# A change to a kernel

A Trainium2 kernel in Tile. Each change is traced through the code before it is run; then its result is given, and at the end why.

## The inputs

From the reference program:

~~~python
D_MODEL = 1024
BATCH = 1
SEQ = 1024
DEPTH = 1
CHUNK = 64
D_MIX = D_MODEL
NORM_EPS = 1e-5
GLA_HEADS = 4
GLA_WIDTH = 3 * D_MIX // 8
GLA_DV = GLA_WIDTH // GLA_HEADS
GLA_DK = GLA_DV // 2
GLA_GATE_RANK = 16
GLA_GATE_TEMP = 16.0
RET_HEADS = 4
RET_WIDTH = 3 * D_MIX // 8
RET_DV = RET_WIDTH // RET_HEADS
RET_DK = RET_DV // 2
ROPE_BASE = 10000.0
S5_WIDTH = D_MIX - GLA_WIDTH - RET_WIDTH
S5_GROUP_DIM = 16
S5_GROUPS = S5_WIDTH // S5_GROUP_DIM
S5_STATE = 64
N_EXPERTS = 32
TOP_K = 4
D_FF = D_MODEL
SWIGLU_LIMIT = 7.0
SWIGLU_ALPHA = 1.702
EXPERT_BLOCK = 128
IN_SIZES = (GLA_HEADS * GLA_DK, GLA_HEADS * GLA_DK, GLA_WIDTH, GLA_WIDTH, GLA_GATE_RANK,
            RET_HEADS * RET_DK, RET_HEADS * RET_DK, RET_WIDTH, RET_WIDTH, S5_WIDTH)
IN_COLS = sum(IN_SIZES)
kernel_name = 'hybrid_gla_retnet_s5_moe_adaln'
_first_inputs = setup_inputs
_narrow_inputs = setup_inputs
~~~

The reference program's inputs, by name, type and shape:

~~~text
x: float32 [1, 1024, 1024]
c: float32 [1, 1024]
norm1_w: float32 [1, 1024]
norm2_w: float32 [1, 1024]
w_mod: float32 [1, 1024, 6144]
b_mod: float32 [1, 6144]
w_in: float32 [1, 1024, 2576]
gla_w_a2: float32 [1, 16, 192]
gla_b_a: float32 [1, 192]
gla_norm_w: float32 [1, 384]
ret_norm_w: float32 [1, 384]
s5_a_re: float32 [1, 16, 64]
s5_a_im: float32 [1, 16, 64]
s5_log_dt: float32 [1, 16]
s5_b_re: float32 [1, 16, 64, 16]
s5_b_im: float32 [1, 16, 64, 16]
s5_c_re: float32 [1, 16, 16, 64]
s5_c_im: float32 [1, 16, 16, 64]
s5_d: float32 [1, 256]
s5_w_glu: float32 [1, 256, 256]
s5_b_glu: float32 [1, 256]
w_out: float32 [1, 1024, 1024]
router_w: float32 [1, 1024, 32]
router_b: float32 [1, 32]
w_up: float32 [1, 32, 1024, 2048]
b_up: float32 [1, 32, 2048]
w_down: float32 [1, 32, 1024, 1024]
b_down: float32 [1, 32, 1024]
final_norm_w: float32 [1024]
~~~

## The kernel

This version passes the check below. Parts that the changes do not touch are left out, as marked.

~~~python
import math
from contextlib import ExitStack
import numpy as np
import concourse.bass as bass
import concourse.tile as tile
from concourse import mybir
from concourse.bass import ds
from concourse._compat import with_exitstack
F32 = mybir.dt.float32
F16 = mybir.dt.float16
I32 = mybir.dt.int32
U32 = mybir.dt.uint32
AF = mybir.ActivationFunctionType
OP = mybir.AluOpType
AX = mybir.AxisListType
D = 1024
T = 1024
NT = T // 128
EPS = 1e-5
SW = 256.0
SX = 4.0
UN = 1.0 / (SW * SX)
GH, DK, DV = 4, 48, 96
# ... lines 24 to 27 left out
NE = 32
TOPK = 4
STRIDE = 1152
SG, SP, SH, SL = 16, 64, 16, 8
SN = T // SL
CAPS = [210, 192, 182, 174, 168, 164, 160, 158, 154, 150, 148, 146, 142, 140, 138, 136,
# ... lines 34 to 36 left out
ORDER = [r for q in range(15) for r in (29 - q, q)] + [30, 31]
BANKS = {"j": 2, "g": 3, "s": 2, "o": 1}
CST = {}
def _constants():
    cols = {}
    parts = []
    at = 0
    def add(name, a):
        nonlocal at
# ... lines 46 to 49 left out
        cols[name] = (at, a.shape[1])
        at += a.shape[1]
        parts.append(a)
# ... lines 53 to 63 left out
    CST["first"] = at
# ... lines 65 to 76 left out
    add("thr", (np.array(CAPS)[:, None] + 128 * np.arange(8)[None, :]).reshape(1, -1))
# ... lines 78 to 84 left out
def _rope():
# ... lines 86 to 91 left out
    ks = np.tile(1.0 / dec, (NT, 1))[:, :, None] * DK ** -0.5
    both = []
    for f in (np.cos(ang), np.sin(ang)):
        both.append(np.concatenate([f[:, None, :] * qs, f[:, None, :] * ks], axis=1).reshape(T, 192))
# ... lines 96 to 102 left out
def build(ctx, tc, A, out, dbg=None):
    nc = tc.nc
    V, S, G, PE, SY = nc.vector, nc.scalar, nc.gpsimd, nc.tensor, nc.sync
    dbg = dbg or {}
    MULT, ADD, SUB, MIN, MAX = OP.mult, OP.add, OP.subtract, OP.min, OP.max
# ... lines 108 to 111 left out
    def pst(shape=(128, 512), dt=F32, tag="g"):
        return ps.tile(list(shape), dt, name=f"ps_{tag}", bufs=BANKS[tag])
# ... lines 114 to 116 left out
    SY.dma_start(C[:, 0:W0], A["consts"][:, 0:W0])
# ... lines 118 to 138 left out
    idtab = dram.tile([NE * STRIDE, 2], I32, name="idtab")
# ... lines 140 to 145 left out
    def split(hi, lo, src, scale):
        S.activation(hi, src, AF.Copy, scale=scale)
        V.scalar_tensor_tensor(lo, src, scale, hi, op0=MULT, op1=SUB)
# ... lines 149 to 164 left out
    w_mod, w_in, w_out, xs_in = A["w_mod"][0], A["w_in"][0], A["w_out"][0], A["x"][0]
# ... lines 166 to 171 left out
    def load_next(n=1):
        for _ in range(n):
            if blocks:
                src, k, cols, nk = blocks.pop(0)
                w = early.pop(0) if early and len(staged_w) >= 4 else wst.tile([128, 1152], F32, name="wst")
                width = sum(c1 - c0 for c0, c1 in cols)
                w3 = w[:, 0:nk * width].rearrange("p (k n) -> p k n", k=nk)
                at = 0
                for c0, c1 in cols:
                    SY.dma_start(w3[:, :, at:at + c1 - c0],
                                 src[k * 128:(k + nk) * 128, c0:c1].rearrange("(k p) n -> p k n", p=128))
                    at += c1 - c0
                staged_w.append(w)
    def want(src, *cols, nk=1):
        blocks.extend((src, k, cols, nk) for k in range(0, 8, nk))
# ... lines 187 to 189 left out
    want(w_in, (C_SU, C_SU + 256), (C_GA, C_GA + 16), nk=4)
    want(w_in, (0, GLA_COLS))
    for k in range(8):
        blocks.append((w_in, k, ((C_RQ, C_RQ + RET_COLS),), 1))
        blocks.append((w_mod, k, ((2048, 3072),), 1))
    want(w_mod, (3072, 4096))
    for k in OUT_ORDER:
        blocks.append((w_out, k, ((0, D),), 1))
    want(w_mod, (4096, 5120))
    want(w_mod, (5120, 6144))
    def small(name, shape=(128, SG)):
        return s5p.tile(list(shape), F32, name=name)
    def temp(name, shape=(128, SG)):
        return s5t.tile(list(shape), F32, name=name)
    NV = 72
    vrow = temp("vrow", [NV, 128])
    for r0, src in ((0, A["b_mod"]), (48, A["c"]), (56, A["norm1_w"]), (64, A["norm2_w"])):
        n = src.shape[1] // 128
        SY.dma_start(vrow[r0:r0 + n, :], src.rearrange("o (k p) -> (o k) p", p=128))
# ... lines 209 to 217 left out
    for q, nm in enumerate(("s5_a_re", "s5_a_im")):
        G.dma_start(nat[:, q], A[nm][0][:, None, :].to_broadcast([16, 2, SP]))
    dt = temp("dt")
    G.dma_start(dt, row_bcast(A["s5_log_dt"][0], SG))
# ... lines 222 to 236 left out
    G.dma_start(wa2[0:16, :], A["gla_w_a2"][0])
    G.dma_start(wa2[16:17, :], A["gla_b_a"])
    def load_rest():
        br, bi = (A[n][0].rearrange("g p h -> p g h") for n in ("s5_b_re", "s5_b_im"))
        for t, r, b in ((X1, 0, br), (X1, 64, bi), (X2, 0, bi), (X2, 64, br)):
            SY.dma_start(t[r:r + 64], b)
        for fl in range(2):
            for q in range(2):
                SY.dma_start(cn[:, :, fl, q, :], A[("s5_c_re", "s5_c_im")[q ^ fl]][0].rearrange(
                    "(m g) h p -> (g h) m p", m=2))
        SY.dma_start(b2, A["s5_b_glu"].rearrange("o (m p) -> (o m) p", p=128))
        SY.dma_start(drow.rearrange("p g h -> p (g h)"), row_bcast(A["s5_d"][0], 256, 16))
        yield
        SY.dma_start(C[:, W0:W], A["consts"][:, W0:W])
        yield
        SY.dma_start(wglu, A["s5_w_glu"][0].rearrange("(k p) n -> p k n", p=128))
        nb = STRIDE // 128
# ... lines 254 to 267 left out
    S.activation(cond, vec[:, 48:56], AF.Exp, scale=-1.0)
    V.tensor_scalar(cond, cond, 1.0, None, op0=ADD)
# ... lines 270 to 311 left out
    def mod_block(b):
        ac = pBc["pB"].tile([128, 1024], F32, name="ac")
        G.memset(ac, 0.0)
        SY.dma_start(ac[0:1, :], A["b_mod"][0:1, b * 1024:(b + 1) * 1024])
# ... lines 316 to 320 left out
    def mod_rows(ac):
        for q in range(2):
            p = pst(tag="og"[q])
            PE.matmul(p, ones, ac[:, q * 512:(q + 1) * 512], start=True, stop=True)
            yield slice(q * 512, (q + 1) * 512), p
# ... lines 326 to 333 left out
    def precise_exp(x, name, shape):
        k, q = temp(name + "k", shape), temp(name + "q", shape)
        V.tensor_scalar(x, x, -87.0, 88.0, op0=MAX, op1=MIN)
# ... lines 337 to 339 left out
        V.tensor_scalar(k, k, MAGIC, None, op0=SUB)
# ... lines 341 to 353 left out
        e = s5t.tile(list(shape), I32, name=name + "e")
        V.tensor_scalar(e, k, 127.0, float(2 ** 23), op0=ADD, op1=MULT)
        yield
        V.tensor_tensor(x, q, e.bitcast(F32), op=MULT)
# ... lines 358 to 367 left out
        V.tensor_tensor(dt, dt, dtm, op=MULT)
# ... lines 369 to 380 left out
        V.tensor_tensor(LM, LM, LMm, op=MULT)
# ... lines 382 to 384 left out
    def s5_turn():
# ... lines 386 to 390 left out
        V.tensor_scalar(kk, kk, MAGIC, None, op0=SUB)
# ... lines 392 to 399 left out
        V.tensor_scalar(th, yy, 1536.0, None, op0=ADD)
        yield
        V.tensor_scalar(th, th, 1536.0, None, op0=SUB)
        yield
        V.tensor_tensor(tl, yy, th, op=SUB)
# ... lines 405 to 410 left out
        V.tensor_tensor(xm, bm(th), mv, op=MULT)
        yield
        V.tensor_scalar(x2m, xm, MAGIC, None, op0=ADD)
        yield
        V.tensor_scalar(x2m, x2m, MAGIC, None, op0=SUB)
        yield
        V.tensor_tensor(xm, xm, x2m, op=SUB)
        yield
        V.tensor_tensor(x2m, bm(tl), mv, op=MULT)
        yield
        V.tensor_tensor(xm, xm, x2m, op=ADD)
# ... lines 422 to 424 left out
        V.tensor_tensor(x2m, xm, xm, op=MULT)
# ... lines 426 to 435 left out
        V.scalar_tensor_tensor(sn1, sn1, 1.0, xm, op0=ADD, op1=MULT)
        yield
        V.tensor_scalar(cs1, cs1, 1.0, None, op0=ADD)
# ... lines 439 to 452 left out
    def s5_tables(b, B):
        sn1, cs1 = turn["s"], turn["c"]
        gs = slice(4 * b, 4 * b + 4)
        def over(x, lo, n):
            y = x[:, gs, lo:lo + n]
            return (y[:, :, None, :] if n == 16 else y[:, :, :, None]).to_broadcast([128, 4, 8, 16])
        cb, sb, ca, sa = over(cs1, 9, 16), over(sn1, 9, 16), over(cs1, 25, 8), over(sn1, 25, 8)
        for nm, pairs, op in (("cos", ((cb, ca), (sb, sa)), SUB), ("sin", ((sb, ca), (cb, sa)), ADD)):
            t = s5w.tile([128, 512], F32, name=nm)
# ... lines 462 to 467 left out
            B[nm] = t
    def s5_weights():
        are, aim = lam[:, 0, :], lam[:, 1, :]
        den, t16, fr, fi, nr = (temp(n) for n in ("den", "t16", "fr", "fi", "nr"))
        V.tensor_tensor(den, are, are, op=MULT)
        V.tensor_tensor(t16, aim, aim, op=MULT)
        V.tensor_tensor(den, den, t16, op=ADD)
# ... lines 475 to 480 left out
        V.tensor_tensor(fr, nr, are, op=MULT)
        V.tensor_tensor(t16, ni, aim, op=MULT)
        V.tensor_tensor(fi, ni, are, op=MULT)
        V.tensor_tensor(tb2, nr, aim, op=MULT)
        yield
        V.tensor_tensor(fr, fr, t16, op=ADD)
        V.tensor_tensor(fi, fi, tb2, op=SUB)
        V.tensor_tensor(fr, fr, den, op=MULT)
        V.tensor_tensor(fi, fi, den, op=MULT)
# ... lines 490 to 494 left out
        V.tensor_tensor(bb, X1, b16(fr), op=MULT)
        V.tensor_tensor(bp, X1, b16(fi), op=MULT)
        yield
        V.tensor_tensor(tb, X2, b16(fi), op=MULT)
        V.tensor_tensor(bb, bb, tb, op=ADD)
        yield
        V.tensor_tensor(tb, X2, b16(fr), op=MULT)
        V.tensor_tensor(bp, bp, tb, op=SUB)
# ... lines 503 to 530 left out
    def transpose16(src, dst, eng, tag):
        p = pst((128, 1024), F16, tag)
        for k in range(8):
            PE.transpose(p[:, k * 128:(k + 1) * 128], src[:, k * 128:(k + 1) * 128], id16)
# ... lines 535 to 543 left out
        S.activation(junk, x, AF.Square, accum_out=ss)
# ... lines 545 to 550 left out
    def n1_norm(i):
        if i < NT:
            xr, r = sums.pop(i)
            S.activation(xr, xt[i], AF.Copy, scale=r)
# ... lines 555 to 561 left out
    def n1_scale(i):
        if i < NT:
            hd = hds[i] = p1.tile([128, 8, 128], F32, name="hd")
            for q, p in enumerate(hp.pop(i)):
                if i:
                    ks = slice(4 * q, 4 * q + 4)
                    V.tensor_tensor(hd[:, ks], p.rearrange("p (k t) -> p k t", k=4),
                                    ab1[:, 0, ks, None].to_broadcast([128, 4, 128]), op=MULT)
                    G.tensor_tensor(hd[:, ks], hd[:, ks], ab1[:, 1, ks, None].to_broadcast([128, 4, 128]), op=ADD)
# ... lines 571 to 575 left out
    def n1_split(i, eng=G, parts=1):
        if i < NT:
            hd = hds.pop(i)
            hT = ht1[i] = p1.tile([128, 2, 8, 128], F16, name="hTa", bufs=3)
            for q in range(parts):
                ks = slice(q * 8 // parts, (q + 1) * 8 // parts)
                S.copy(hT[:, 0, ks], hd[:, ks])
                eng.tensor_tensor(hT[:, 1, ks], hd[:, ks], hT[:, 0, ks], op=SUB)
# ... lines 584 to 586 left out
    def n1_proj(i, mid=lambda: None):
# ... lines 588 to 593 left out
        S.activation(gaT[0:16, :], z[0:16, 256:384], AF.Copy, scale=UN)
        mid()
        p = pst(tag="j")
        for m in range(2):
            for k in range(8):
                ms = slice(m * 128, (m + 1) * 128)
                mm3(p[:, ms], wsu[:, 0, k, ms], wsu[:, 1, k, ms], hT[:, 0, k, :], hT[:, 1, k, :],
                    m == 0 and k == 0, m == 1 and k == 7)
        PE.matmul(z[:, 0:192], gaT[0:17, :], wa2, start=True, stop=True)
        S.activation(suT[:, :, :, 16 * i:16 * i + 16].rearrange("p m l n -> p m n l"),
                     p[:, 0:256].rearrange("p (m n l) -> p m n l", m=2, l=SL), AF.Copy, scale=UN)
# ... lines 605 to 609 left out
        S.activation(e, e, AF.Exp, scale=-1.0)
        S.activation(e, e, AF.Ln, bias=1.0)
        zp[i] = z, e
    def n1_decay(i):
        if i >= 0:
            z, e = zp.pop(i)
            V.scalar_tensor_tensor(laA[:, i, :, 0:DK], z[:, 0:192].rearrange("p (h d) -> p h d", h=4), 0.0,
                                   e.rearrange("p (h d) -> p h d", h=4), op0=MIN, op1=SUB)
    def split_next(hi, lo, n):
        split(hi, lo, staged_w.pop(0)[:, :n], SW)
        load_next()
    hTs = {}
    def load_hT(i, key=None):
        if i < NT:
            t = front.tile([128, 2, 8, 128], F16, name="hTb", bufs=2)
            SY.dma_start(t.rearrange("p s k t -> p (s k t)"), hT_d[i])
            hTs[i if key is None else key] = t
    def proj_group(hT, w, c0, c1, mid, tag="j"):
        p = pst(tag=tag)
        for k in range(8):
            if k == 4:
                mid()
            PE.matmul(p[:, :c1 - c0], hT[:, 0, k, :], w[:, 0, k, c0:c1], start=k == 0, stop=False,
                      skip_group_check=True)
            PE.matmul(p[:, :c1 - c0], hT[:, 0, k, :], w[:, 1, k, c0:c1], start=False, stop=False,
                      skip_group_check=True)
            PE.matmul(p[:, :c1 - c0], hT[:, 1, k, :], w[:, 0, k, c0:c1], start=False, stop=k == 7,
                      skip_group_check=True)
        return p[:, :c1 - c0]
# ... lines 639 to 662 left out
    for k in (0, 4):
        w = staged_w.pop(0)[:, :1088]
        hi, lo = (wsu[:, q, k:k + 4, :].rearrange("p k n -> p (k n)") for q in range(2))
        S.activation(w, w, AF.Copy, scale=SW)
        S.activation(hi, w, AF.Copy)
        G.tensor_tensor(lo, w, hi, op=SUB)
# ... lines 669 to 714 left out
    s5w = s5c.enter_context(tc.tile_pool(name="s5w", bufs=2))
    p2c = ExitStack()
    p2 = p2c.enter_context(tc.tile_pool(name="p2", bufs=2, side="right"))
    glaT = front.tile([128, 2, 3, T], F16, name="glaT")
    s5T = front.tile([128, 2, 2, T], F16, name="s5T")
    def silu_gate(pool, p, nw):
        e = pool.tile([128, 384], F32, name="ge", bufs=1)
        S.activation(e, p, AF.Tanh, scale=0.5 * UN)
        g = pool.tile([128, 384], F32, name="gx")
        V.scalar_tensor_tensor(g, e, 1.0, p, op0=ADD, op1=MULT)
# ... lines 725 to 739 left out
        G.tensor_tensor(r, r, mhalf, op=OP.pow)
        return mv, r
    def head_norm(pool, o, gate, mv, r, center):
        y = pool.tile([128, 4, DV], F32, name="yh")
        o4 = o.rearrange("p (h v) -> p h v", h=4)
        if center:
            for h in range(4):
                V.tensor_scalar(y[:, h, :], o4[:, h, :], mv[:, h, 0:1], r[:, h:h + 1], op0=SUB, op1=MULT)
# ... lines 748 to 750 left out
        V.tensor_tensor(yf, yf, gate, op=MULT)
# ... lines 752 to 754 left out
    def head_turn(hh, dst):
# ... lines 756 to 759 left out
        S.activation(dst, p[:, 0:768].rearrange("p (q k t) -> p q k t", q=2, k=3), AF.Copy)
    def update_state(Sn, So, P, dec):
        for h in range(4):
            a, r = h // 2, h % 2
            rs, vs_ = slice(64 * r, 64 * r + 64), slice(96 * r, 96 * r + 96)
            dec(Sn[rs, a, vs_], So[rs, a, vs_], P[rs, a * 192 + 96 * r:a * 192 + 96 * r + 96], a, rs, h)
    def persist(pool, name, shape, n=2, eng=None):
        r = []
        for q in range(n):
            t = pool.tile(list(shape), F32, name=f"{name}{q}", bufs=1)
            (eng or G).memset(t, 0.0)
            r.append(t)
        return r
    mask4 = gmask[:, None, :].to_broadcast([128, 4, 128])
    U = s5w.tile([128, SG, SN], F32, name="U", bufs=1)
    TPs = [s5w.tile([128, 4, 128], F32, name=f"TP{q}", bufs=1) for q in range(2)]
    def s5_products(b, B):
        gs = slice(4 * b, 4 * b + 4)
# ... lines 778 to 787 left out
        V.tensor_tensor(INJ, INJ, tg, op=SUB)
# ... lines 789 to 798 left out
        G.tensor_tensor(GE, GE, tg, op=ADD)
# ... lines 800 to 808 left out
        V.tensor_tensor(KS[:, :, 0:16], KS[:, :, 0:16], drow[:, gs, :], op=ADD)
# ... lines 810 to 815 left out
    def s5_scan(b, B):
        gs = slice(4 * b, 4 * b + 4)
        GE, injT = B["GE"], B["injT"]
        p = pst(tag="s")
        for q in range(4):
            PE.matmul(p[:, q * 128:(q + 1) * 128], injT[:, q, :], U[:, 4 * b + q, :],
# ... lines 822 to 829 left out
        V.tensor_tensor(v1, p2_, sinb, op=MULT)
        G.tensor_tensor(vs, vs, cosb, op=MULT)
        yield
        V.tensor_tensor(v1, v1, vs, op=ADD)
        xs = s5w.tile([128, 512], F32, name="xs", bufs=1)
        for q in range(4):
            sl = slice(q * 128, (q + 1) * 128)
# ... lines 837 to 843 left out
        V.tensor_tensor(v2, p3_, sinb, op=MULT)
        G.tensor_tensor(xs, xs, cosb, op=MULT)
        yield
        V.tensor_tensor(xs, xs, v2, op=SUB)
# ... lines 848 to 850 left out
        for q in range(4):
            PE.matmul(p4[:, q * 128:(q + 1) * 128], TP[:, q, :], U[:, 4 * b + q, :],
# ... lines 853 to 862 left out
    def s5_gate():
        yT = s5w.tile([128, SG, SN], F32, name="U", bufs=1).rearrange("p (m l) n -> p m l n", m=2)
        for m in range(2):
            SY.dma_start(yT[:, m], y_d[m * 128:(m + 1) * 128])
        for _ in range(6):
            yield
        dump("yT", yT.rearrange("p m l n -> p (m l n)"))
        gls = []
        def gate_in(q):
            yf = yT[:, q // 2].rearrange("p l n -> p (l n)")[:, (q % 2) * 512:(q % 2) * 512 + 512]
# ... lines 873 to 875 left out
            gls.append((gl, yf))
        def gate_out():
            gl, yf = gls.pop(0)
            S.activation(gl, gl, AF.Tanh, scale=0.044715 * math.sqrt(2.0 / math.pi))
# ... lines 880 to 888 left out
        for m in range(2):
            for hf in range(2):
                ls = slice(hf * 4, hf * 4 + 4)
                p = pst(tag="s")
                for k in range(2):
                    PE.matmul(p, wglu[:, k, m * 128:(m + 1) * 128],
                              yT[:, k, ls, :].rearrange("p l n -> p (l n)"), start=k == 0, stop=k == 1)
                e = s5w.tile([128, 512], F32, name="vs")
                S.activation(e, p, AF.Tanh, bias=bgl[:, m:m + 1], scale=0.25)
                yield
                V.scalar_tensor_tensor(e, e, 1.0, yT[:, m, ls, :].rearrange("p l n -> p (l n)"), op0=ADD, op1=MULT)
                er = e.rearrange("p (l n) -> p n l", l=4)
                dsts = [s5T[:, q, m, :].rearrange("p (n l) -> p n l", l=SL)[:, :, ls] for q in range(2)]
                S.activation(dsts[0], er, AF.Copy, scale=0.25 * SX)
                V.scalar_tensor_tensor(dsts[1], er, 0.25 * SX, dsts[0], op0=MULT, op1=SUB)
# ... lines 904 to 921 left out
    q1s, k1s, kes, mxs = (persist(p2, n, [128, 4, 64]) for n in ("q1", "k1", "ke", "mx"))
# ... lines 923 to 927 left out
    L = {}
    def pr(t, a, rs=slice(0, 128)):
        return t[rs, 2 * a:2 * a + 2, :].rearrange("p h d -> p (h d)")
    def gla_decay(i):
        g = L[i] = {}
# ... lines 933 to 944 left out
        es = g["es"] = p2.tile([128, 4 * DK + 2], F32, name="es")
        S.activation(en.rearrange("p h d -> p (h d)"), c1[:, 0:192], AF.Exp, scale=-1.0 / 16)
        S.activation(ex.rearrange("p q h d -> p (q h d)"), c1[:, 0:384], AF.Exp, scale=1.0 / 16)
        S.activation(es, c2[:, 0:194], AF.Exp, scale=1.0 / 16)
    def gla_qk(i, mid):
        u, g = i % 2, L[i]
# ... lines 951 to 955 left out
        es4 = g["es"][:, 0:192].rearrange("p (h d) -> p h d", h=4)
# ... lines 957 to 961 left out
    def gla_gate(i, mid):
        p = gpj.pop("g") if i == 0 else proj_group(hTs[i], wA, C_GG, C_GA, mid)
        L[i]["gate"] = silu_gate(p2, p, gnw)
    def gla_v(i, mid):
        p = gpj.pop("v") if i == 0 else proj_group(hTs[i], wA, C_GV, C_GG, mid)
        v = L[i]["v"] = p2.tile([128, 384], F32, name="v")
        S.activation(v, p, AF.Copy, scale=UN)
    def gla_turn(i):
        u, g = i % 2, L[i]
        tk, tq = pst(tag="o"), pst()
        tk3 = tk[:, 0:384].rearrange("p (a b t) -> p a b t", a=2, b=3)
        for a in range(2):
            PE.transpose(tk3[:, a, 0:3:2, :], pr(k1s[u], a), ident)
            PE.transpose(tk3[:, a, 1, :], pr(mxs[u], a, slice(0, 64)), ident[0:64, 0:64])
        for a in range(2):
            PE.transpose(tq[:, a * 192:a * 192 + 128], pr(q1s[u], a), ident)
            PE.transpose(tq[:, a * 192 + 128:a * 192 + 192], pr(mxs[u], a, slice(64, 128)), ident[64:128, 64:128])
# ... lines 979 to 981 left out
        for r in range(2):
            rs = slice(64 * r, 64 * r + 64)
# ... lines 984 to 986 left out
    def gla_scores(i):
        u, kT, qbd = i % 2, L[i]["kT"], qbds[i % 2]
# ... lines 989 to 1004 left out
    def outer(ks, v):
        P = pst()
        for a in range(2):
            PE.matmul(P[:, a * 192:a * 192 + 192], ks(a), v[:, a * 192:a * 192 + 192], start=a == 0,
                      stop=a == 1, skip_group_check=True)
        return P
    def gla_out(i):
        u, g = i % 2, L[i]
        So, Sn = Sg[u], Sg[1 - u]
        if i + 1 < NT:
            P = outer(lambda a: pr(kes[u], a), g["v"])
            es = g["es"]
            update_state(Sn, So, P, lambda o_, s_, p_, a, rs, h: V.scalar_tensor_tensor(
                o_, s_, es[rs, 192 + a:193 + a], p_, op0=MULT, op1=ADD))
        attend(g, g["q2T"], So, scs[u], g["v"])
        g["mv"], g["r"] = head_stats(p2, g["o"][:, 0:384], False)
    def gla_norm(i):
        g = L[i]
        g["hh"] = head_norm(p2, g["o"][:, 0:384], g["gate"], g["mv"], g["r"], False)
    def gla_end(i):
        head_turn(L[i]["hh"], glaT[:, :, :, i * 128:(i + 1) * 128])
    pBc = {}
    def open_ret():
# ... lines 1028 to 1036 left out
        SY.dma_start(pBc["rope"].rearrange("p c h d -> p (c h d)"), A["rope"][0:128].rearrange("t c d -> t (c d)"))
    def ret_rope(i, p, rope):
# ... lines 1039 to 1045 left out
        V.tensor_tensor(qk[:, :, 0:24], m[:, 0, :, 0, :], m[:, 1, :, 1, :], op=SUB)
        V.tensor_tensor(qk[:, :, 24:48], m[:, 1, :, 0, :], m[:, 0, :, 1, :], op=ADD)
    def weights2():
# ... lines 1049 to 1059 left out
        for sl, p in mod_rows(ac):
            S.activation(pBc["g1s"][:, sl], p, AF.Copy, scale=UN)
# ... lines 1062 to 1065 left out
        for sl, p in mod_rows(ac):
            S.activation(pBc["sh2"][:, sl], p, AF.Copy, scale=SX)
            yield
    G.dma_start(gnw, row_bcast(A["gla_norm_w"][0], 384))
    for l in range(SL):
        r = SL - 1 - l
        SY.dma_start(U[16 * r:16 * r + 16], su_d[:, l, :].rearrange("(g h) n -> h g n", h=SH))
# ... lines 1073 to 1148 left out
    def load_rope(i):
        if i < NT:
            R[i] = {"rope": p3.tile([128, 2, 8, 24], F32, name="rope")}
            SY.dma_start(R[i]["rope"].rearrange("p c h d -> p (c h d)"),
                         A["rope"][i * 128:(i + 1) * 128].rearrange("t c d -> t (c d)"))
    R[0] = {}
    SY.dma_start(rnw, row_bcast(A["ret_norm_w"][0], 384))
    load_rope(1)
    SY.dma_start(rw, A["router_w"][0].rearrange("(k p) e -> p k e", p=128))
    SY.dma_start(rb, row_bcast(A["router_b"][0], NE))
# ... lines 1159 to 1162 left out
    def ret_gate(i, mid, p=None):
        R[i]["gate"] = silu_gate(p3, proj_group(hTs[i], wB, 768, 1152, mid) if p is None else p, rnw)
    def ret_v(i, mid, p=None):
        p = proj_group(hTs[i], wB, 384, 768, mid) if p is None else p
        v = R[i]["v"] = p3.tile([128, 384], F32, name="vr")
        S.activation(v, p, AF.Copy, scale=UN)
    def ret_turn(i):
# ... lines 1170 to 1175 left out
        for r in range(2):
            rs = slice(64 * r, 64 * r + 64)
# ... lines 1178 to 1196 left out
    def ret_norm(i):
        g = R[i]
        g["hh"] = head_norm(p3, g["o"][:, 0:384], g["gate"], g["mv"], g["r"], True)
# ... lines 1200 to 1202 left out
    def mix(op, src, k, kk_, sl, first, last):
        hi, lo = src[:, 0, k, sl], src[:, 1, k, sl]
        for q in range(2):
            cs = slice(q * 512, (q + 1) * 512)
            PE.matmul(op[q], hi, wO[:, 0, kk_, cs], start=first, stop=False, skip_group_check=True)
            PE.matmul(op[q], hi, wO[:, 1, kk_, cs], start=False, stop=False, skip_group_check=True)
        for q in range(2):
            cs = slice(q * 512, (q + 1) * 512)
            PE.matmul(op[q], lo, wO[:, 0, kk_, cs], start=False, stop=last, skip_group_check=True)
    def out_a(i, tag="s", mid=lambda: None):
        g = O[i]
        sl = slice(i * 128, (i + 1) * 128)
# ... lines 1215 to 1220 left out
    def out_mm(i):
        g, rT = O[i], R[i]["rT"]
        for q in range(2):
            cs = slice(q * 512, (q + 1) * 512)
# ... lines 1225 to 1228 left out
    def out_last(i, mid):
# ... lines 1230 to 1234 left out
        cols = [slice(q * 512, (q + 1) * 512) for q in range(2)]
        for q, cs in enumerate(cols):
# ... lines 1237 to 1248 left out
        for cs in cols:
            V.tensor_tensor(hl[:, 1, cs], u[:, cs], hl[:, 0, cs], op=SUB)
# ... lines 1251 to 1254 left out
    def out_b(i):
        g = O[i]
        sl = slice(i * 128, (i + 1) * 128)
        for k in range(3):
            mix(g["op"], R[i]["rT"], k, 3 + k, slice(0, 128), False, k == 2)
        x1 = g["x1"] = p3.tile([128, D], F32, name="x1")
        for q in range(2):
            cs = slice(q * 512, (q + 1) * 512)
# ... lines 1263 to 1268 left out
    def out_norm(i, parts=0):
# ... lines 1270 to 1277 left out
        cols = [slice(q * D // max(parts, 1), (q + 1) * D // max(parts, 1)) for q in range(max(parts, 1))]
# ... lines 1279 to 1282 left out
        for cs in cols:
            eng.tensor_tensor(hl[:, 1, cs], hd[:, cs], hl[:, 0, cs], op=SUB)
# ... lines 1285 to 1298 left out
    def out_route(i, tag="o"):
# ... lines 1300 to 1310 left out
        V.max(out=m8, in_=lg)
        V.max_index(out=i8, in_max=m8, in_values=lg)
        sm = g["sm"] = p3.tile([128, 16], F32, name="sm")
        V.tensor_scalar(sm[:, 8:9], m8[:, 0:1], -1.0, None, op0=MULT)
        S.activation(sm[:, 0:4], m8[:, 0:4], AF.Exp, bias=sm[:, 8:9], accum_out=sm[:, 9:10])
# ... lines 1316 to 1320 left out
        with nc.allow_low_precision(reason="counts up to 4"):
# ... lines 1322 to 1326 left out
    def out_place(i):
# ... lines 1328 to 1332 left out
        V.tensor_tensor(cnt_h, cnt_h, m16, op=ADD)
# ... lines 1334 to 1336 left out
        V.scalar_tensor_tensor(dest, sm[:, 4:8], float(STRIDE), sm[:, 10:14], op0=MULT, op1=ADD)
        for k in range(TOPK):
# ... lines 1339 to 1341 left out
            for s in scattered:
                tc.declare_no_dep(st.ins, s.ins, reason="every choice has a row of its own")
            scattered.append(st)
    def weights3():
        SY.dma_start(a2, row_bcast(A["norm2_w"][0], D))
# ... lines 1347 to 1448 left out
    mc = mctx.enter_context(tc.tile_pool(name="mc", bufs=1))
    stg = mctx.enter_context(tc.tile_pool(name="stg", bufs=NSTG))
    whl = mctx.enter_context(tc.tile_pool(name="whl", bufs=LOOK + 1))
    mx = mctx.enter_context(tc.tile_pool(name="mx", bufs=2))
    def tpt(shape=(128, 512), dt=F32):
        return tpp.tile(list(shape), dt, name="tp")
    SS = SW * SX
    SA = 16.0
    with tc.manual_schedule():
        bf = mc.tile([NE, 3 * D], F32, name="bf")
        SY.dma_start(bf[:, 0:2 * D], A["b_up"][0])
        SY.dma_start(bf[:, 2 * D:3 * D], A["b_down"][0])
# ... lines 1461 to 1471 left out
        V.tensor_tensor(r1, r1, r2, op=ADD)
        rank = mc.tile([NE, 1], F32, name="rank")
        V.tensor_reduce(rank, r1, op=ADD, axis=AX.X)
# ... lines 1475 to 1485 left out
        nbf = mc.tile([1, NE, 8], F32, name="nbf")
        V.tensor_tensor(nbf, ordf[:, NE:2 * NE, None].to_broadcast([1, NE, 8]),
                        cc("thr", 1).rearrange("p (r j) -> p r j", j=8), op=OP.is_gt)
        tot = mc.tile([1, 1], F32, name="tot")
        V.tensor_reduce(tot, nbf.rearrange("p r j -> p (r j)"), op=ADD, axis=AX.X)
        nbi = mc.tile([1, 1], I32, name="nbi")
        V.tensor_copy(nbi, tot)
        BALL = mc.tile([128, NE, 24], F32, name="BALL")
        g2s = mc.tile([128, 8], F32, name="g2s")
        V.tensor_scalar(g2s, g2c, 1.0 / (SW * SA), None, op0=MULT)
        fw = mc.tile([128, D], F32, name="fw")
    def bias_low(q):
        cs = slice(q * D, (q + 1) * D)
        G.tensor_tensor(bhl[:, 1, cs], bf[:, cs], bhl[:, 0, cs], op=SUB)
    def bias_table(g):
        p = tpt()
        for q in range(12):
            m = g * 12 + q
            for z in range(2):
                PE.matmul(p[:, q * NE:(q + 1) * NE], bhl[:, z, m * 128:(m + 1) * 128], P16,
                          start=q == 0 and z == 0, stop=q == 11 and z == 1, skip_group_check=True)
        for q0 in (0, 4, 8):
            m0 = g * 12 + q0
            dst = BALL[:, :, m0:m0 + 4].rearrange("p r m -> p m r")
            src = p[:, q0 * NE:(q0 + 4) * NE].rearrange("p (m r) -> p m r", m=4)
            if m0 < 8:
                V.tensor_scalar(dst, src, SS, None, op0=MULT)
            elif m0 < 16:
                V.tensor_scalar(dst, src, SS, SS, op0=MULT, op1=ADD)
            else:
                V.tensor_tensor(dst, src, g2c[:, m0 - 16:m0 - 12, None].to_broadcast([128, 4, NE]), op=MULT)
    w_up, w_down = A["w_up"][0], A["w_down"][0]
    class Expert:
        def __init__(self, n, e, row, bias, q):
            self.n, self.get_e, self.get_row, self.bias, self.q = n, e, row, bias, q
            self.eid = None
# ... lines 1522 to 1533 stand in the diff
            row = self.get_row(q)
            for j, (r0, c) in enumerate(self.rows):
                t = mx.tile([c, 2], I32, name=f"ids{j}", bufs=5)
                ld = q.dma_start(t, idtab[ds(row + r0, c), :])
                for s in after:
                    tc.add_manual_dep(ld.ins, s.ins.name, mybir.DependencyInfo(mybir.DependencyClass.Sync, mybir.DependencyReason.DATA),
                                      reason="every entry of the table")
                self.ids.append(t)
        def gather(self):
            self.xr = []
            for j, (r0, c) in enumerate(self.rows):
                x = mx.tile([c, 2 * D], F16, name=f"xr{j}", bufs=2)
                G.indirect_dma_start(out=x, out_offset=None, in_=h2s[:, :],
                                     in_offset=bass.IndirectOffsetOnAxis(ap=self.ids[j][:, 0:1], axis=0))
                self.xr.append(x)
            self.xT = mx.tile([128, 16, self.n], F16, name="xT")
        def turn_x(self):
            def piece(j, q):
                r0, c = self.rows[j]
                p = tpt((128, 8, c), F16)
                for k in range(8):
                    kk_ = q * 8 + k
                    PE.transpose(p[:, k, :], self.xr[j][:, kk_ * 128:(kk_ + 1) * 128], id16[0:c, 0:c])
                S.copy(self.xT[:, q * 8:q * 8 + 8, r0:r0 + c], p)
            return [(0 + 2 * j + q, lambda j=j, q=q: piece(j, q)) for j in range(len(self.rows)) for q in range(2)]
# ... lines 1559 to 1586 stand in the diff
            b = m // self.x.per
            o = (m % self.x.per) * n
            return self.ac[:, b, o:o + n]
        def matmul(self, k, h, l):
            x = self.x
            if self.ac is None:
                self.ac = acp.tile([128, 3, 512], F32, name="ac")
            if self.kind == "D":
                xh, xl = x.aT[:, 0, k, :], x.aT[:, 1, k, :]
            else:
                xh, xl = x.xT[:, k, :], x.xT[:, 8 + k, :]
            for m in range(self.nm):
                o = (k % self.nk * self.nm + m) * 128
                ms = slice(o, o + 128)
                dst = self.loc(m)
                PE.matmul(dst, h[:, ms], xh, start=k == 0 and m % x.per == 0, stop=False, skip_group_check=True)
# ... lines 1603 to 1639 stand in the diff
                x.yT = mx.tile([128, 8, x.n], F32, name="yT", bufs=1)
            def evac(q):
                for i, m in enumerate(self.ms):
                    b = i // x.per
                    if b // 2 != q:
                        continue
                    S.activation(x.yT[:, m, :], self.loc(i), AF.Identity, scale=g2s[:, m:m + 1], bias=x.bias(16 + m))
            ps_ = [(q, lambda q=q: evac(q)) for q in range(2)]
            if self.ms[-1] != 7:
                return ps_
            yr = {}
            def rows(j, q):
                r0, c = x.rows[j]
                if q == 0:
                    yr[j] = mx.tile([c, D], F32, name=f"yr{j}", bufs=1)
                y = yr[j]
                p = tpt()
                for m in range(4):
                    PE.transpose(p[0:c, m * 128:(m + 1) * 128], x.yT[:, q * 4 + m, r0:r0 + c], ident)
                S.activation(y[:, q * 512:(q + 1) * 512], p[0:c, :], AF.Copy, scale=x.ids[j][:, 1:2].bitcast(F32))
                if q == 1:
                    G.indirect_dma_start(out=acc_d[:, :],
                                         out_offset=bass.IndirectOffsetOnAxis(ap=x.ids[j][:, 0:1], axis=0),
                                         in_=y, in_offset=None, compute_op=ADD)
            if x.final:
                return ps_ + [(3, lambda: x.final(x))]
            return ps_ + [(3 + 2 * j + q, lambda j=j, q=q: rows(j, q)) for j in range(len(x.rows)) for q in range(2)]
    def split_w(w):
        h = whl.tile([128, 1024], F16, name="wh")
        l = whl.tile([128, 1024], F16, name="wl")
        S.activation(h, w, AF.Copy, scale=SW)
        V.scalar_tensor_tensor(l, w, SW, h, op0=MULT, op1=SUB)
        return h, l
    def run_phases(seq, extra_tasks, look, nst, first=(), ahead=None):
        steps = [(pi, k) for pi in range(len(seq)) for k in range(0, 8, seq[pi].nk)]
        n = len(steps)
        staged, halves = {}, {}
        def do_dma(s):
            if s < n:
                pi, k = steps[s]
                staged[s] = seq[pi].dma(k)
        def do_split(s):
            if s < n:
                halves[s] = split_w(staged.pop(s))
        ahead = ahead or (lambda left: look)
        nxt = look
        for s in range(min(n, look + nst)):
            do_dma(s)
            if s >= nst:
                do_split(s - nst)
            for at, t in first:
                if s - nst == at:
                    t()
        for s, (pi, k) in enumerate(steps):
            if k == 0:
                tasks = (seq[pi - 1].epilogue() if pi else []) + extra_tasks.get(pi, [])
            h, l = halves.pop(s)
            for q in range(k, k + seq[pi].nk):
                for slot, t in tasks:
                    if slot == q:
                        t()
                seq[pi].matmul(q, h, l)
            while nxt <= s + ahead(n - s):
                do_split(nxt)
                nxt += 1
            do_dma(s + look + nst)
        for _, t in seq[-1].epilogue():
            t()
    def make(r):
        def load(eng):
            return eng.value_load(ordi[0:1, r:r + 1], min_val=0, max_val=NE - 1)
        return Expert(CAPS[r], lambda: load(SY), lambda q: load(q) * STRIDE, lambda m: BALL[:, r, m:m + 1], G)
    class FinalNorm:
        def __init__(self):
            self.x, self.r = {}, {}
        def load(self, i):
            x = self.x[i] = stg.tile([128, D], F32, name="wf")
            SY.dma_start(x, acc_d[i * 128:(i + 1) * 128, :])
        def square(self, i):
            junk = mx.tile([128, D], F32, name="yr1", bufs=1)
            ss = mx.tile([128, 1], F32, name="fs", bufs=NT)
            S.activation(junk, self.x[i], AF.Square, accum_out=ss)
            G.tensor_scalar(ss, ss, 1.0 / D, EPS, op0=MULT, op1=ADD)
            G.tensor_tensor(ss, ss, mhalf[:, 0:1], op=OP.pow)
            self.r[i] = ss
        def store(self, i):
            x = self.x[i]
            V.scalar_tensor_tensor(x, x, self.r[i], fw, op0=MULT, op1=MULT)
            SY.dma_start(out[i * 128:(i + 1) * 128, :], x)
    class LastRows:
        def gather(self, x):
            c = x.n
            self.x = stg.tile([128, D], F32, name="wf")[0:c, :]
            G.indirect_dma_start(out=self.x, out_offset=None, in_=acc_d[:, :],
                                 in_offset=bass.IndirectOffsetOnAxis(ap=x.ids[0][:, 0:1], axis=0))
        def finish(self, x):
            c = x.n
            ids = x.ids[0]
            z = stg.tile([128, D], F32, name="wf")[0:c, :]
            junk = mx.tile([128, D], F32, name="yr1", bufs=1)
            y = self.y = mx.tile([c, D], F32, name="ly", bufs=1)
            ss = mx.tile([128, 2], F32, name="ls", bufs=1)[0:c, :]
            for q in range(2):
                p = tpt()
                cs = slice(q * 512, (q + 1) * 512)
                for m in range(4):
                    PE.transpose(p[0:c, m * 128:(m + 1) * 128], x.yT[:, q * 4 + m, :], ident)
# ... lines 1747 to 1751 left out
            for q in range(2):
                cs = slice(q * 512, (q + 1) * 512)
# ... lines 1754 to 1756 left out
    with tc.manual_schedule():
        ex = [make(r) for r in ORDER]
# ... lines 1759 to 1766 left out
        for j, x in enumerate(ex):
            if j + 1 < NE:
                nx = ex[j + 1]
                extra_tasks.setdefault(len(seq) - 1 if j else 0, []).append((0 if j else 3, nx.gather))
            if j + 2 < NE:
                extra_tasks.setdefault(len(seq), []).append((5, ex[j + 2].load_ids))
            seq += x.phases("A")
            if j + 1 < NE:
                extra_tasks.setdefault(len(seq) - 1 if j else len(seq), []).append(nx)
# ... lines 1776 to 1778 left out
        extra_tasks.setdefault(2, []).append((4, lambda: SY.dma_start(fw, row_bcast(A["final_norm_w"], D))))
        extra_tasks.setdefault(len(seq) - 1, []).extend([(7, lambda i=i: fin.load(i)) for i in range(NT)] + [(7, lambda: last.gather(ex[-1]))])
# ... lines 1781 to 1789 left out
        ex[-1].final = finish
        extra_tasks = {k: [t for z in v for t in (z.turn_x() if isinstance(z, Expert) else [z])]
# ... lines 1792 to 1794 left out
    with tc.If(over > 0):
        G.indirect_dma_start(out=acc_d[:, :], out_offset=bass.IndirectOffsetOnAxis(ap=ex[-1].ids[0][:, 0:1], axis=0),
                             in_=last.y, in_offset=None)
        bias_d = dram.tile([NE, 128, 24], F32, name="bias_d")
        for r in range(NE):
            SY.dma_start(bias_d[r], BALL[:, r, :])
        val = mc.tile([1, 4, 256], F32, name="oval")
        v8 = [val[:, q, :].rearrange("p (r j) -> p r j", j=8) for q in range(4)]
        V.tensor_tensor_scan(val[:, 0, :], ones[0:1, 0:1].to_broadcast([1, 256]),
                             nbf.rearrange("p r j -> p (r j)"), 0.0, op0=MULT, op1=ADD)
        V.tensor_tensor(val[:, 0, :], val[:, 0, :], nbf.rearrange("p r j -> p (r j)"), op=MULT)
        V.tensor_copy(v8[1], ordf[:, 0:NE, None].to_broadcast([1, NE, 8]))
        V.scalar_tensor_tensor(v8[2], v8[1], float(STRIDE), cc("thr", 1).rearrange("p (r j) -> p r j", j=8),
                               op0=MULT, op1=ADD)
        V.tensor_copy(v8[3], cc("iota", 1)[:, 0:NE, None].to_broadcast([1, NE, 8]))
        vb = mc.tile([64, 4, 256], F32, name="ovb")
        for q in range(4):
            p = tpt()
            PE.matmul(p[0:64, 0:256], ones[0:1, 0:64], val[:, q, :], start=True, stop=True)
            V.tensor_copy(vb[:, q, :], p[0:64, 0:256])
        V.tensor_scalar(vb[:, 0, :], vb[:, 0, :], -1.0, cc("pcol", 64), op0=ADD, op1=OP.is_equal)
        oc = mc.tile([64, 3], F32, name="ocol")
        ol = mc.tile([1, 3, 64], I32, name="olist")
        p = tpt()
        for q in range(3):
            V.tensor_tensor(vb[:, q + 1, :], vb[:, q + 1, :], vb[:, 0, :], op=MULT)
            V.tensor_reduce(oc[:, q:q + 1], vb[:, q + 1, :], op=ADD, axis=AX.X)
            PE.transpose(p[0:1, q * 64:(q + 1) * 64], oc[:, q:q + 1], ident[0:64, 0:64])
        V.tensor_copy(ol.rearrange("p q s -> p (q s)"), p[0:1, 0:192])
        with tc.For_i(0, over, 1) as bi:
            e = SY.value_load(ol[0:1, 0, ds(bi, 1)], min_val=0, max_val=NE - 1)
            row = SY.value_load(ol[0:1, 1, ds(bi, 1)], min_val=0, max_val=(NE - 1) * STRIDE + T)
            ri = SY.value_load(ol[0:1, 2, ds(bi, 1)], min_val=0, max_val=NE - 1)
            bt = mx.tile([128, 24], F32, name="bt", bufs=1)
            SY.dma_start(bt, bias_d[ds(ri, 1)].rearrange("o p m -> (o p) m"))
            x = Expert(128, lambda: e, lambda q: row, lambda m: bt[:, m:m + 1], SY)
            x.load_ids()
            x.gather()
            for _, t in x.turn_x():
                t()
            run_phases(x.phases("A") + x.phases("B") + x.phases("D"), {}, 3, 2)
            fin = FinalNorm()
            for i in range(NT):
                fin.load(i)
                fin.square(i)
                fin.store(i)
    mctx.close()
_INS = ['x', 'c', 'norm1_w', 'norm2_w', 'w_mod', 'b_mod', 'w_in', 'gla_w_a2', 'gla_b_a', 'gla_norm_w', 'ret_norm_w',
        's5_a_re', 's5_a_im', 's5_log_dt', 's5_b_re', 's5_b_im', 's5_c_re', 's5_c_im', 's5_d', 's5_w_glu', 's5_b_glu',
        'w_out', 'router_w', 'router_b', 'w_up', 'b_up', 'w_down', 'b_down', 'final_norm_w']
def extra():
    return {"consts": _CARR, "rope": _RARR}
def kernel(**inputs):
    import concourse.bacc as bacc
    from concourse.bass_utils import run_bass_kernel_spmd
    nc = bacc.Bacc("TRN2", target_bir_lowering=False, num_devices=1)
    arrays, aps = {}, {}
    for name, a in [(n, inputs[n]) for n in _INS] + list(extra().items()):
        a = np.ascontiguousarray(a)
        arrays[f"in_{name}_dram"] = a
        aps[name] = nc.dram_tensor(f"in_{name}_dram", a.shape, mybir.dt.from_np(a.dtype), kind="ExternalInput").ap()
    out = nc.dram_tensor("out_0_dram", (T + 128, D), F32, kind="ExternalOutput").ap()
    with tile.TileContext(nc) as tc:
        build(tc, aps, out)
    r = run_bass_kernel_spmd(nc, [arrays], core_ids=[0])
    return r.results[0]["out_0_dram"][0:T].reshape(1, T, D)
~~~

## The check

Each version is built for the chip and then run in the instruction-level simulator with its race detector on. The run must end, and the outputs must be finite and agree with the reference within bounds. A version can fail by a data race, a semaphore race, a deadlock, NaN or inf, wrong values, a read of memory that it has not written, or a refusal by the build. The simulator fills memory that was never written with NaN and refuses most reads of bytes that still belong to an earlier tile. Tile gives a tile its slot at its first write; tiles of one tag take their slots in the order in which the code first writes them, while other ready work may be reordered; a deadlock over slots is found when the kernel is built. The race detector takes semaphore waits and drains, with what follows from them, as order. Queue order serves between TensorE's matmuls and transposes, except in the row-tile case below; on another engine it does not order a compute instruction's write after an earlier compute instruction's read, whatever the distance. It also counts as data races, when nothing orders them, two engines on one PSUM bank and 32-partition quadrant, reads included; two matmuls from different row tiles of one tiling mode into one bank and quadrant; and two Pool instructions in which different Q7 cores both read or both write the same 16 partitions, the cores being counted from each operand's start partition. A wait on an engine's compute instruction covers its earlier compute instructions. Most reads of SBUF or PSUM bytes last written under another tensor's name are refused, padding included.

## Change 1, to the kernel above

~~~diff
--- before.py
+++ after.py
@@ -1522,12 +1522,14 @@
             self.rows = [(0, min(n, 128))] + ([(128, n - 128)] if n > 128 else [])
             self.per = 512 // n
             if 3 * self.per >= 8:
-                self.up = [[0, 1, 2, 3], [4, 5, 6, 7]]
-                self.down = [list(range(8))]
+                every = list(range(8))
+                self.up = [[("G", every)], [("L", every)]]
+                self.down = [every]
             else:
-                self.up = [[0, 1], [2, 3], [4, 5], [6, 7]]
-                self.down = [[0, 1, 2, 3], [4, 5, 6, 7]]
-            self.aT = self.yT = self.final = None
+                lo, hi = [0, 1, 2, 3], [4, 5, 6, 7]
+                self.up = [[("G", lo), ("L", lo)], [("G", hi), ("L", hi)]]
+                self.down = [lo, hi]
+            self.aT = self.yT = self.glu = self.final = None
         def load_ids(self, after=(), q=None):
             self.ids = []
             q = q or self.q
@@ -1559,28 +1561,21 @@
         def phases(self, which):
             if which == "D":
                 return [Phase(self, "D", m) for m in self.down]
-            h = len(self.up) // 2
-            return [Phase(self, "U", m) for m in (self.up[:h] if which == "A" else self.up[h:])]
+            return [Phase(self, kind, m) for kind, m in self.up["AB".index(which)]]
     class Phase:
         def __init__(self, x, kind, ms):
             self.x, self.kind, self.ms = x, kind, ms
-            self.nm = len(ms) * (2 if kind == "U" else 1)
+            self.nm = len(ms)
             self.nk = 8 // self.nm
             self.ac = None
         def dma(self, k):
             x, f, nk = self.x, len(self.ms) * 128, self.nk
             if x.eid is None:
                 x.eid = x.get_e()
-            c0 = self.ms[0] * 128
+            c0 = self.ms[0] * 128 + (D if self.kind == "L" else 0)
             w = stg.tile([128, 1024], F32, name="wf")
-            ks = slice(k * 128, (k + nk) * 128)
-            if self.kind == "D":
-                src = w_down[ds(x.eid, 1), ks, c0:c0 + f].rearrange("o (k p) n -> (o p) k n", p=128)
-                SY.dma_start(w.rearrange("p (k n) -> p k n", k=nk), src)
-            else:
-                for q in range(nk):
-                    src = w_up[ds(x.eid, 1), (k + q) * 128:(k + q + 1) * 128, :].rearrange("o p (f n) -> (o p) f n", f=2)
-                    SY.dma_start(w[:, q * 2 * f:(q + 1) * 2 * f].rearrange("p (f n) -> p f n", f=2), src[:, :, c0:c0 + f])
+            src = (w_down if self.kind == "D" else w_up)[ds(x.eid, 1), k * 128:(k + nk) * 128, c0:c0 + f]
+            SY.dma_start(w.rearrange("p (k n) -> p k n", k=nk), src.rearrange("o (k p) n -> (o p) k n", p=128))
             return w
         def loc(self, m):
             n = self.x.n
@@ -1603,37 +1598,49 @@
                 PE.matmul(dst, h[:, ms], xl, start=False, stop=False, skip_group_check=True)
                 PE.matmul(dst, l[:, ms], xh, start=False, stop=k == 7, skip_group_check=True)
         def epilogue(self):
-            return self.act_pieces() if self.kind == "U" else self.y_pieces()
-        def act_pieces(self):
-            x, nf = self.x, len(self.ms)
-            n = x.n
+            return {"G": self.glu_pieces, "L": self.lin_pieces, "D": self.y_pieces}[self.kind]()
+        def halves(self):
+            return [(i, self.ms[i:i + self.nm // 2]) for i in range(0, self.nm, self.nm // 2)]
+        def glu_pieces(self):
+            x, n = self.x, self.x.n
+            def clamp(i, ms):
+                if i == 0:
+                    x.glu = mx.tile([128, self.nm, n], F32, name="eg", bufs=1)
+                for q, m in enumerate(ms):
+                    V.tensor_scalar(x.glu[:, i + q, :], self.loc(i + q), x.bias(m), 7.0 * SS, op0=ADD, op1=MIN)
+            def gate(i, ms):
+                g = x.glu[:, i:i + len(ms)].rearrange("p m n -> p (m n)")
+                s = mx.tile([128, len(ms) * n], F32, name="es", bufs=1)
+                S.activation(s, g, AF.Sigmoid, scale=1.702 / SS)
+                G.tensor_tensor(g, g, s, op=MULT)
+            out = []
+            for q, (i, ms) in enumerate(self.halves()):
+                out += [(q, lambda i=i, ms=ms: clamp(i, ms)), (1 + 2 * q, lambda i=i, ms=ms: gate(i, ms))]
+            return sorted(out, key=lambda t: t[0])
+        def lin_pieces(self):
+            x, n = self.x, self.x.n
             if x.aT is None:
                 x.aT = mx.tile([128, 2, 8, n], F16, name="aT")
-            f0 = self.ms[0]
             t = {}
-            def flat(z):
-                return z.rearrange("p m n -> p (m n)")
-            def glu():
-                g = t["g"] = mx.tile([128, nf, n], F32, name="eg")
-                for m in range(nf):
-                    V.tensor_scalar(g[:, m, :], self.loc(m), x.bias(f0 + m), 7.0 * SS, op0=ADD, op1=MIN)
-            def lin():
-                ln = t["l"] = mx.tile([128, nf, n], F32, name="el")
-                for m in range(nf):
-                    V.tensor_scalar(ln[:, m, :], self.loc(nf + m), x.bias(8 + f0 + m), 8.0 * SS, op0=ADD, op1=MIN)
-            def sig():
-                t["s"] = mx.tile([128, nf, n], F32, name="es", bufs=1)
-                S.activation(flat(t["s"]), flat(t["g"]), AF.Sigmoid, scale=1.702 / SS)
-            def gs():
-                G.tensor_tensor(flat(t["g"]), flat(t["g"]), flat(t["s"]), op=MULT)
-            def prod():
-                V.scalar_tensor_tensor(flat(t["l"]), flat(t["l"]), -6.0 * SS, flat(t["g"]), op0=MAX, op1=MULT)
-            def high():
-                S.activation(flat(x.aT[:, 0, f0:f0 + nf, :]), flat(t["l"]), AF.Copy, scale=SA / (SS * SS))
-            def low():
-                V.scalar_tensor_tensor(flat(x.aT[:, 1, f0:f0 + nf, :]), flat(t["l"]), SA / (SS * SS),
-                                       flat(x.aT[:, 0, f0:f0 + nf, :]), op0=MULT, op1=SUB)
-            return [(0, glu), (1, sig), (1, lin), (2, gs), (3, prod), (4, high), (4, low)]
+            def lin(i, ms):
+                t[i] = mx.tile([128, len(ms), n], F32, name="el")
+                for q, m in enumerate(ms):
+                    V.tensor_scalar(t[i][:, q, :], self.loc(i + q), x.bias(8 + m), 8.0 * SS, op0=ADD, op1=MIN)
+                t[i] = t[i].rearrange("p m n -> p (m n)")
+            def prod(i, ms):
+                V.scalar_tensor_tensor(t[i], t[i], -6.0 * SS, x.glu[:, i:i + len(ms)].rearrange("p m n -> p (m n)"),
+                                       op0=MAX, op1=MULT)
+            def part(q, ms):
+                return x.aT[:, q, ms[0]:ms[0] + len(ms), :].rearrange("p m n -> p (m n)")
+            def high(i, ms):
+                S.activation(part(0, ms), t[i], AF.Copy, scale=SA / (SS * SS))
+            def low(i, ms):
+                V.scalar_tensor_tensor(part(1, ms), t[i], SA / (SS * SS), part(0, ms), op0=MULT, op1=SUB)
+            out = []
+            for q, (i, ms) in enumerate(self.halves()):
+                for at, f in ((0, lin), (1, prod), (2, high), (2, low)):
+                    out.append((q + at, lambda i=i, ms=ms, f=f: f(i, ms)))
+            return sorted(out, key=lambda t: t[0])
         def y_pieces(self):
             x = self.x
             if x.yT is None:
~~~

### Trace

1. The diff in order.
 - `Expert.__init__`: `self.up` becomes lists of `(kind, ms)`. Experts with `3 * per >= 8` get one "G" and one "L" phase over all 8 column blocks; the others get G lo, L lo, G hi, L hi. `glu` is added.
 - `phases`: A and B index `self.up`.
 - `Phase.__init__` and `dma`: `nm = len(ms)`, `c0` gains `D` for "L", and there is one DMA into `wf` for every kind.
 - `epilogue`: `act_pieces` is replaced by `glu_pieces` (tags `eg` bufs=1, `es` bufs=1) and `lin_pieces` (tags `aT`, `el`), with new slots. PSUM reads go through `self.loc`.

2. Shapes. n=210: per=512//210=2, 3*2=6, so the second form; nm=4, nk=2. n=174 is also per 2. n=168: per=3, 9>=8, first form; nm=8, nk=1. n=128: per=4, first form. For nm=8 and per=3, `b = m // per` reaches 7//3=2, inside `[128, 3, 512]`. For nm=4 and per=2, b reaches 1. A bank holds per*n elements, 504 for n=168, below 512. PSUM addressing closes.

3. Weights. Does the packed tile match `matmul`? `f = len(ms) * 128` is 1024 with nk=1 or 512 with nk=2, so nk*f=1024 fills `wf` exactly. `matmul` takes columns `(k % nk * nm + m) * 128`; at k=5, nk=2, nm=4, m=3 that is (4+3)*128=896, which is block k=5, column block 3. The removed source split `(f n)` with f=2, so the linear half starts at column 1024, and `c0 = ms[0]*128 + D` gives 1024 for lo and 1536 for hi. Destination dim 0 is the 128 partitions; later dims stay inside a row. It closes.

4. Values. `clamp` adds `bias(m)` and takes min 7*SS; `gate` multiplies by Sigmoid with 1.702/SS; `lin` adds `bias(8 + m)`, which `bias_table` stores with +SS for m0 in 8..15, and takes min 8*SS; `prod` takes max -6*SS. These are the removed formulas. Bias indices end at 15, and `y_pieces` starts at 16. `x.glu` is indexed by position i; the matching L phase has the same ms, so the halves agree. It closes.

5. Engines. GpSimd's only new operands are `g` and `s`, both SBUF tiles. The Trainium skill's PSUM page bars GpSimd from PSUM; the PSUM reads stay on VectorE in `clamp` and `lin`, one PSUM tensor each, with SBUF outputs. It closes.

6. `x.glu` with bufs=1. The allocation is at `clamp` with i==0, slot 0 of the phase after G. The old reads precede the new first write in code order. SBUF: `eg` was two slots of 4*170*4=2720 bytes; it is now one slot of 5440 at most for n=170, so growth is nil. It closes.

7. Does each D matmul come after the write of its `aT` block? `run_phases` takes `tasks = seq[pi - 1].epilogue()` and, for each q, runs tasks whose slot equals q and then `seq[pi].matmul(q, h, l)`. So L's pieces run inside the phase following L.
 Slots from `for at, f in ((0, lin), (1, prod), (2, high), (2, low))` plus q are: half 0 has lin 0, prod 1, high and low 2; half 1 has lin 1, prod 2, high and low 3.

8. Second form, L hi followed directly by D lo. Blocks 0..3 were written in the phase after L lo. Blocks 4,5 are written at slot 2 and blocks 6,7 at slot 3, while the D matmul reads block 4 at q=4. Every write precedes its read. It closes.

9. First form, L followed directly by D. L holds `every`, so half 0 is blocks 0..3, written at slot 2, and no earlier phase wrote any block. If D follows:
 - q=0: only `lin(0)` runs, then `matmul(0)` reads `x.aT[:, 0, 0, :]` and `x.aT[:, 1, 0, :]`.
 - q=1: `prod(0)` and `lin(4)` run, then `matmul(1)` reads block 1.
 - q=2: `high` and `low` write blocks 0..3 for the first time; block 2 is read after that.
 - q=3: blocks 4..7 are written.
 Blocks 0 and 1 are therefore consumed before any instruction writes them. `x.aT` is not None, because `lin_pieces` makes the tile object when the tasks are formed, but `tile()` writes nothing. The removed code put blocks 0..3 in during the phase after A and, where D follows B directly, blocks 4..7 at slot 4, just ahead of `matmul(4)`.

10. Does D directly follow L anywhere? The lines that place B and D in the main sequence are left out, so the order there cannot be settled; a sequence that puts another expert's phase between L and D would avoid step 9 for those experts. The overflow block is printed in full: `run_phases(x.phases("A") + x.phases("B") + x.phases("D"), {}, 3, 2)` with `Expert(128, ...)`. Here per=4 and 3*4=12>=8, so the sequence is [G every, L every, D every], and adjacency is certain. Phase 2's tasks are L's pieces, and `matmul(0)` comes before `high`.

11. Can Tile mend this by dependence? Dependences follow the order in which code records accesses. A read recorded before the first write has no producer to wait for; the later `high` becomes a write after that read. The tile also takes its slot at its first write, which lies after the read. Hence `matmul(0)` has either no tile bytes of its own or stale or unwritten ones. The block is traced when the kernel is built, even if `over` is 0 at run time.

12. Remaining places. `es` and `el` sizes per half are at most 4*170 elements, as before. `halves` on D is never called. `sorted` by slot is stable, so high stays before low and lin before prod of the same half. The last phase is D, so the tail loop still handles only y pieces. Nothing else opens.

13. Weighing. The certain fault is the read of `aT` blocks 0 and 1 by the D matmuls ahead of `high` and `low`, in the overflow sequence, and in the main one wherever D follows L. Left open is whether the unseen order shields the main run and how the check words its objection to a read with no earlier write. The forecast is a failure as a read of memory never written, with a build-time refusal or slot cycle as lesser alternatives.

Verdict before the run: it reads memory that it has not written, or goes out of bounds (chance of passing: 13 in 100).

### Result

The version read memory that it had not written, or went out of bounds.

~~~text
RuntimeError: Attempt to read data for sbuf tensor aT_33114 (id: 3380) accessed memory that's potentially conflicting with
  - aT_31525 (line 1623, id: 3228)
~~~

## Trying a fix

Steps 9 to 11 found this fault: the read of aT_33114 is a D matmul ahead of `high` and `low`, and aT_31525, made at line 1623, still owns the bytes. The message does not say which sequence it came from. Half 0 must be finished at slot 0.

~~~diff
--- before.py
+++ after.py
@@ -1639,6 +1639,6 @@
             out = []
             for q, (i, ms) in enumerate(self.halves()):
-                for at, f in ((0, lin), (1, prod), (2, high), (2, low)):
-                    out.append((q + at, lambda i=i, ms=ms, f=f: f(i, ms)))
+                for f in (lin, prod, high, low):
+                    out.append((q, lambda i=i, ms=ms, f=f: f(i, ms)))
             return sorted(out, key=lambda t: t[0])
         def y_pieces(self):
~~~

Half 0 writes blocks 0 to 3 at slot 0, before `matmul(0)`, and half 1 writes blocks 4 to 7 at slot 1, before `matmul(4)`. The stable sort keeps the four pieces of each half in order, and `gate` ran a phase earlier. No tile grows. The earlier first write of `aT` and the left-out sequence lines carry a small risk, as does a second fault that the first one hid; a pass is likely. Chance of passing: 88 in 100.

The patched version passed the check.

The run confirms that the read and anything behind it are cleared in the check; the patched version was not run on a chip. It cures the fault. It gives up the spread of `prod`, `high` and `low` over later slots for every expert, also where another phase stands between L and D. The forecast's "blocks 0 to 3" and "blocks 4 to 7" hold for `every` only; after L hi the halves write 4,5 and 6,7.

## Why change 1 failed

The rule is write before read in recorded order: a read recorded before a tile's first write has no producer to wait for. It comes from the code and the check. Before the change, a fitting expert entered D with blocks 0..3 written in an earlier phase, so at most 4..7 were left to D. On a chip the result would be wrong too, by inference, wherever L over `every` is followed directly by its D and both run; the overflow loop runs only when `over` is above 0. These matmuls would consume stale activations (not run).

The trace in hindsight. Step 9 decided it, and step 10 made the adjacency certain for the overflow sequence; the patched version moves the slots in `lin_pieces`, so it serves whether or not another phase stands between L and D. Step 6 is false in "two slots of 4*170*4=2720 bytes": the largest printed cap with `per` 3 is 168, so 4*168*4=2688 bytes per slot, and the new slot is 8*168*4=5376. Growth is still nil. Step 13 is too wide in "in the main one wherever D follows L": by step 8, which holds, L hi followed directly by D lo writes every block before its read, so only experts of the first form are exposed. The left-out order of the main sequence stays open, since neither the message nor the pass tells which sequence held the read. The result settles part of step 13's doubt: the read was refused as one of another tile's bytes, and no slot cycle was reported.

To carry over. When phases are merged and a phase's epilogue runs inside the next phase, list for each consumer step the slot that writes its block, and do it separately for any item whose consumer phase follows with no other phase between.
